# Two-layer modulated trunk: attention, convolution, pooling and gated feed-forward

A Trainium2 kernel in Tile, and a series of changes to it. Each change is traced through the code, then its result is given.

The kernel walks `ORDER`, one list of weight tiles for both layers: `load_to` brings tiles into the "raw" and "rawt" slots by DMA ahead of use. `split_to` turns each weight that `mm3` reads into an F32R pair, for most weights in the `NW` "hi" and "lo" slots, and `mm3` sums three TensorE products per pair into PSUM. Modulation comes either from TensorE (`ad0`, `ada`) or from VectorE reductions (`adt`), which `take` puts in `due` and `run_due` issues between matmuls. Residual rows live in `xres`: `norm` normalises them, the closures from `scaled` apply gain, `ALPHA` and offset, and `evict` adds the gated product. Tile derives semaphores and slot waits from tile accesses; `tc.keep_in_program_order` and the load dependencies fix some orders further.

## The inputs

The reference program's inputs, by name, type and shape:

~~~text
x: float32 [1, 256, 1024]
c: float32 [1, 1024]
ctx: float32 [1, 256, 1024]
c_ctx: float32 [1024]
w_ada: float32 [2, 1024, 6144]
b_ada: float32 [2, 6144]
w_in: float32 [2, 1024, 7680]
b_in: float32 [2, 7680]
q_gain: float32 [2, 128]
k_gain: float32 [2, 128]
conv_dw_w: float32 [2, 31, 1024]
conv_dw_b: float32 [2, 1024]
conv_ln_g: float32 [2, 1024]
conv_ln_b: float32 [2, 1024]
conv_pw_w: float32 [2, 1024, 1024]
conv_pw_b: float32 [2, 1024]
pool_w: float32 [2, 4, 256, 256]
pool_scale: float32 [2, 1024]
w_out: float32 [2, 1024, 1024]
b_out: float32 [2, 1024]
ln1_g: float32 [2, 1024]
ln1_b: float32 [2, 1024]
ln2_g: float32 [2, 1024]
ln2_b: float32 [2, 1024]
w_up: float32 [2, 1024, 5632]
ffn_dw_w: float32 [2, 3, 2816]
ffn_dw_b: float32 [2, 2816]
w_down: float32 [2, 2816, 1024]
~~~

## The kernel

This version passes the check below. Parts that the changes do not touch are left out, as marked.

~~~python
from contextlib import ExitStack
import concourse.bass as bass
import concourse.tile as tile
from concourse import mybir
from concourse._compat import with_exitstack
F32 = mybir.dt.float32
F32R = mybir.dt.float32r
AF = mybir.ActivationFunctionType
ALU = mybir.AluOpType
AX = mybir.AxisListType
P = 128
DEPTH = 2
D = 1024
KT = 8
SEQ = 256
NTOK = 512
NH = 8
HD = 128
DFF = 2816
FT = 22
KTAPS = 31
Q_END, K_END, V_END = 1024, 1280, 1536
CONV_END, POOL_END = 3584, 4608
ALPHA = float((2 * DEPTH) ** 0.25)
LN_EPS = 1e-5
RMS_EPS = 1e-6
WINDOWS = (2, 4, 8, 16)
CH = 1024
NW = 5
NRAW = 5
NRAWT = 3
LA = 8
LA0 = 14
NCP = 6
NWARM = 16
LS = 3
NSLOT = 55
HOLD = 3
NFF = 3
S3 = (1, 0)
PV3 = (0, 0)
FLUSH = (13, 14)
LATER = 1
HEAD_AT = (0, 1, 2, 4, 5, 7, 9, 10)
MIX_AT = 4
GRP = 3
GATES = ((0, 2), (0, 5), (1, 2), (1, 5))
TAPS_LATER = 60
NTAPS = ((10, 6, 10, 1000), (12, 7, 11, 1000))
_VEC = [
    ("b_in", 60), ("b_ada", 48), ("dw_b", 8), ("cln_g", 8), ("cln_b", 8), ("pw_b", 8),
    ("pscale", 8), ("b_out", 8), ("ln1_g", 8), ("ln1_b", 8), ("ln2_g", 8), ("ln2_b", 8),
    ("fdw_b", 22), ("fdw_w", 66), ("dw_w", 248),
]
VOFF = {}
_o = 0
for _n, _w in _VEC:
    VOFF[_n] = _o
    _o += _w
NV = _o
_ADA = {(0, "mix"): ((0, 2),), (0, "up"): ((0, 5),), (1, "conv"): ((1, 2),), (1, "up"): ((1, 5),)}
_ADT = {(0, "mix"): ((0, 4), (0, 3)), (0, "up"): ((1, 1),), (0, "down"): ((1, 0), (1, 4), (1, 3))}
PRE = [("conv", 1, j, h) for j in range(8) for h in range(2)] + [("kv", 1, k) for k in range(4)]
PRE += [("q", 1, c, k) for c in range(2) for k in range(4)]
PRE += [(b, 1, j) for b in ("g0", "g2", "pool") for j in range(3)]
SPARE = [("wout", 1, k) for k in range(KT - HOLD, KT)] + [("down", 1, k) for k in range(FT - 8, FT - 5)]
def _spread(main, extra):
    res, n = [], 0
    for i, x in enumerate(main):
        res.append(x)
        while n < len(extra) and n * len(main) < (i + 1) * len(extra):
            res.append(extra[n])
            n += 1
    return res
def weight_order(l):
    o = [("conv", l, j, h) for j in range(8) for h in range(2)]
    o += [("kv", l, k2) for k2 in range(4)]
    o += [("q", l, c, k2) for c in range(2) for k2 in range(4)]
    for n in range(16):
        b, i = (("g0", "g2", "pool")[n % 3], n // 3) if n < 12 else ("g1", n - 12)
        o += [(b, l, 2 * i), (b, l, 2 * i + 1)]
        if n >= MIX_AT and (n - MIX_AT) % 3 == 0 and n - MIX_AT < 12:
            o.append(("plw", l, (n - MIX_AT) // 3))
    o += [("pw", l, c) for c in range(8)]
    ada = {
        ph: [("ada", a, m, k) for a, m in _ADA.get((l, ph), ()) for k in range(KT)] for ph in ("mix", "conv", "up")
    }
    adt = {ph: [("adt", a, m, c) for a, m in _ADT.get((l, ph), ()) for c in range(KT)] for ph in ("mix", "up", "down")}
    o = o[:GRP] + ada["conv"] + o[GRP:20] + _spread(o[20:], _spread(ada["mix"], adt["mix"]) if l == 0 else [])
    o += [("wout", 0, h, p) for h in range(2) for p in range(4)] if l == 0 else [("wout", 1, k) for k in range(KT)]
    up = [("up", l, j, h) for j in range(FT) for h in range(2)]
    o += up[:GRP] + ada["up"] + _spread(up[GRP:], _spread([("pre",) + it for it in PRE if l == 0], adt["up"]))
    if l == 0:
        down = [("down", 0, h, p) for h in range(2) for p in range(FT // 2)]
        o += _spread(down[:-HOLD - 2], adt["down"]) + down[-HOLD - 2:]
    else:
        o += [("down", 1, k) for k in range(FT)]
    return o
def full_order():
    first = [[("ad0", 0, q, k) for k in range(KT)] for q in range(4)]
    xs = [[("x", 0, 2 * q), ("x", 0, 2 * q + 1)] for q in range(4)]
    o = weight_order(0)
    conv = [x for x in o if x[0] == "conv"][:NCP]
    res = first[0] + xs[0] + conv[:2] + first[1][:4] + conv[2:3] + first[1][4:] + conv[3:4] + xs[1]
    res += first[2][:4] + conv[4:5] + first[2][4:] + conv[5:6] + xs[2] + xs[3] + first[3]
    return res + [x for x in o if x not in conv] + weight_order(1)
ORDER = full_order()
def width(it):
    if it[0] in ("x", "pre"):
        return 0
    if it[0] in ("plw", "ad0"):
        return 512
    return 1024
SUMMED = [it for it in weight_order(0) if it[0] in ("g0", "g1", "g2", "pool", "plw", "pw")]
SUMMED = [it for i, it in enumerate(SUMMED) if i % 2]
OFFSET, _o = {}, 0
for _it in ORDER:
    OFFSET[_it] = _o
    _o += P * width(_it)
NWST = _o
OFFSET.update((("pre",) + it, OFFSET[it]) for it in PRE)
@with_exitstack
def trunk(ctx: ExitStack, tc: tile.TileContext, xT, xn, cT, crow, wst, vec, brow, grow, rows, bgate, rope, icnt, ident, out):
    nc = tc.nc
    V, A, G, PE, SP = nc.vector, nc.scalar, nc.gpsimd, nc.tensor, nc.sync
    const = ctx.enter_context(tc.tile_pool(name="const", bufs=1))
    wp = ctx.enter_context(tc.tile_pool(name="wp", bufs=NW))
    sp = ctx.enter_context(tc.tile_pool(name="sp", bufs=1))
    st = ctx.enter_context(tc.tile_pool(name="st", bufs=4))
    dp = ctx.enter_context(tc.tile_pool(name="dp", bufs=1, space=bass.MemoryType.DRAM))
    pmm = ctx.enter_context(tc.tile_pool(name="pmm", bufs=4, space=bass.MemoryType.PSUM))
    pax = ctx.enter_context(tc.tile_pool(name="pax", bufs=3, space=bass.MemoryType.PSUM))
    pad = ctx.enter_context(tc.tile_pool(name="pad", bufs=1, space=bass.MemoryType.PSUM))
    cnt = [0]
    def uid(name):
        cnt[0] += 1
        return f"{name}{cnt[0]}"
    def S(dt=F32, name="s"):
        return sp.tile([P, 512], dt, tag="s", name=uid(name), bufs=NSLOT)
    halves = {}
    def ST(T, dt=F32, name="s"):
        if T > SEQ:
            return S(dt, name)
        if (name, dt) in halves:
            return halves.pop((name, dt))[:, SEQ:]
        t = S(dt, name)
        halves[name, dt] = t
        return t[:, :SEQ]
    strict = [True]
    def pin(ins):
        return tc.keep_in_program_order(ins) if strict else ins
    def mmb():
        return pmm.tile([P, 512], F32, tag="mm", name=uid("mm"))
    def aux():
        return pax.tile([P, 512], F32, tag="ax", name=uid("ax"))
    def sm(w, name, bufs=None):
        return st.tile([P, w], F32, tag=f"sm_{name}", name=uid(name), bufs=bufs)
    ID = const.tile([P, P], F32, name="ID")
    ct = const.tile([P, KT, 2], F32, name="ct")
    A.dma_start(ct, cT.rearrange("p (k s) -> p k s", s=2))
    A.dma_start(ID, ident)
    vt = [const.tile([P, NV], F32, name=f"vt{l}") for l in range(DEPTH)]
    A.dma_start(vt[0], vec[0])
    ic = const.tile([P, 4, 2, 8], F32, name="ic")
    mhalf = const.tile([P, 4], F32, name="mhalf")
    V.memset(mhalf, -0.5)
    def col(l, name, j, n=1):
        o = VOFF[name] + j
        return vt[l][:, o:o + n]
    loads = []
    def load(dst, src, behind=True):
        i = SP.dma_start(dst, src).ins
        if behind and loads:
            tc.add_manual_dep(
                i, loads[-1].name, mybir.DependencyInfo(mybir.DependencyClass.NoSync, mybir.DependencyReason.DATA),
                reason="order of loads",
            )
        loads.append(i)
    raw, split = {}, {}
    bias_of = {}
# ... lines 181 to 185 left out
    def side(i):
        return sides[0] - LA <= i <= sides[-1]
    scr = {}
    ahead = [([j for j in others if j > i] + [len(ORDER) - 1] * LS)[LS - 1] for i in range(len(ORDER))]
    def load_to(i):
        while nxt["load"] <= min(i, len(ORDER) - 1):
# ... lines 192 to 208 left out
            if it[0] in ("adt", "pre") or (not side(nxt["load"]) and nxt["load"] % (NRAW + NRAWT) >= NRAW):
                t = wp.tile([P, CH], F32, tag="rawt", name=f"rawt{nxt['load']}", bufs=NRAWT)
            else:
                t = wp.tile([P, CH], F32, tag="raw", name=f"raw{nxt['load']}", bufs=NRAW)
# ... lines 213 to 215 left out
    def split_to(i):
        while nxt["split"] <= min(i, len(ORDER) - 1):
# ... lines 218 to 232 left out
            hi = wp.tile([P, CH], F32R, tag="hi", name=f"hi{n}")
            lo = wp.tile([P, CH], F32R, tag="lo", name=f"lo{n}")
# ... lines 235 to 244 left out
    def take(it):
        while True:
            i = nxt["use"]
            nxt["use"] += 1
            load_to(i + (LA0 if strict else LA))
            split_to(i if strict or only else ahead[i])
            if ORDER[i][0] not in ("ada", "adt", "pre") and unfinished:
                unfinished[0][0] -= 1
                if not unfinished[0][0]:
                    unfinished.pop(0)[1]()
            if ORDER[i] == it:
                return raw.pop(it) if it[0] == "ad0" else split.pop(it)
            if ORDER[i][0] == "ada":
                ada(*ORDER[i][1:])
            elif ORDER[i][0] in ("adt", "pre"):
                due.append(ORDER[i])
    def take_ada():
        while ORDER[nxt["use"]][0] in ("ada", "adt", "pre"):
            i = nxt["use"]
            nxt["use"] += 1
            load_to(i + LA)
            if ORDER[i][0] == "ada":
                ada(*ORDER[i][1:])
            else:
                due.append(ORDER[i])
        while unfinished:
            unfinished.pop(0)[1]()
    def split_on():
        only.clear()
        split_to(ahead[nxt["use"] - 1])
    sc = const.tile([P, KT, 32], F32, name="sc")
    V.memset(sc, 0.0)
    A.activation(sc[:, :, 0:2], ct, AF.Silu)
    mods = {}
    ada_ps = {}
    gate_row = {}
    def row_tiles(src, name):
        res = []
        for h in range(2):
            res.append(S(name=name))
            load(res[h], src[:, h * 512:(h + 1) * 512].to_broadcast([P, 512]), False)
        return res
    def param_row(l, i):
        n = l * 5 + i
        return row_tiles(rows[n:n + 1, :], "prow")
    unfinished = []
    due = []
    def ada(l, m, k):
        w = raw.pop(("ada", l, m, k))
        if k == 0:
            ada_ps[l, m] = pad.tile([P, 256], F32, tag="ad", name=uid("ad"))
        ps = ada_ps[l, m]
        for j in range(4):
            PE.matmul(
                ps[32 * j:32 * j + 32, :], sc[:, k, :], w[:, j * 256:(j + 1) * 256], start=(k == 0), stop=(k == KT - 1),
            )
        if k == KT - 1:
            del ada_ps[l, m]
            row = sm(256, "adarow", bufs=1)
            if (l, m) in GATES:
                V.tensor_tensor(row, ps, bias_of.pop((l, m))[:, :256], op=ALU.add)
                gate_row[l, m] = dp.tile([2, D], F32, name=uid("grow"))
                for s in range(1 if l else 2):
                    load(
                        gate_row[l, m][s:s + 1, :].rearrange("o (j x) -> (o j) x", j=4),
                        row.rearrange("(j q) x -> j q x", q=32)[:, s, :], False,
                    )
            else:
                V.tensor_copy(row, ps)
                unfinished.append([3, lambda: ada_end(l, m, row)])
    cb = const.tile([P, 2, D], F32, name="cb")
    prod = const.tile([P, D], F32, name="prod")
    def adt(l, m, c):
        w = raw.pop(("adt", l, m, c))
        n = 2 if l == 0 or m < 2 else 1
        if c == 0:
            mods[l, m] = const.tile([P, KT, 2], F32, name=f"mod{l}_{m}")
            if n == 1:
                G.memset(mods[l, m], 0.0)
        for s in range(n):
            tc.keep_in_program_order(V.tensor_tensor_reduce(
                prod, w, cb[:, s], 1.0, col(l, "b_ada", m * 8 + c), ALU.mult, ALU.add, mods[l, m][:, c, s:s + 1],
            ))
    def run_due(n):
        for _ in range(min(n, len(due))):
            it = due.pop(0)
            (adt if it[0] == "adt" else pre)(*it[1:])
    def pre(*it):
        r = raw.pop(("pre",) + it)
        hi = wp.tile([P, CH], F32R, tag="hi", name=uid("prehi"))
        A.activation(hi, r, AF.Copy)
        lo = r.bitcast(F32R)
        tc.keep_in_program_order(V.tensor_tensor(lo, r, hi.bitcast(F32), op=ALU.subtract))
        scr[it] = dp.tile([P, CH], F32, name=uid("scr"))
        load(scr[it], r, False)
    def ada_end(l, m, row):
        pt = aux()
        for b in range(2):
            PE.transpose(pt[:, b * P:(b + 1) * P], row[:, b * P:(b + 1) * P], ID)
        mt = const.tile([P, KT, 2], F32, name=f"mod{l}_{m}")
        V.tensor_tensor(
            mt.rearrange("p (j b) s -> p b j s", b=2),
            pt[:, :256].rearrange("p (b j x) -> p b j x", b=2, j=4)[:, :, :, 0:2],
            col(l, "b_ada", m * 8, 8).rearrange("p (j b) -> p b j", b=2).unsqueeze(3).to_broadcast([P, 2, 4, 2]),
            op=ALU.add,
        )
        mods[l, m] = mt
    def bc2(c):
        return c.unsqueeze(2).to_broadcast([P, KT, 2])
    def mm3(ps, pairs, first=True, last=True):
        n = len(pairs)
        for i, ((lh, ll), (rh, rl)) in enumerate(pairs):
            pin(PE.matmul(ps, lh, rh, start=(first and i == 0), stop=False))
            pin(PE.matmul(ps, lh, rl, start=False, stop=False))
            pin(PE.matmul(ps, ll, rh, start=False, stop=(last and i == n - 1)))
    def part(hl, a, b):
        if isinstance(hl[0], tuple):
            return tuple(x[a // 512][:, a % 512:a % 512 + b - a] for x in hl)
        return hl[0][:, a:b], hl[1][:, a:b]
    def lo_of(src, hi, T, name="l"):
        lo = ST(T, F32R, name + "lo")
        V.tensor_tensor(lo[:, :T], src[:, :T], hi[:, :T].bitcast(F32), op=ALU.subtract)
        return lo
    def hilo(src, T, name="x"):
        hi = ST(T, F32R, name + "hi")
        A.activation(hi[:, :T], src[:, :T], AF.Copy)
        return hi, lo_of(src, hi, T, name)
    def maybe_parts(split, src, T, name):
        if split:
            return hilo(src, T, name)
        t = ST(T, name=name)
        A.activation(t[:, :T], src[:, :T], AF.Copy)
        return t
    def mm_maybe(ps, pairs):
        n = len(pairs)
        if isinstance(pairs[0][0][0], tuple):
            mm3(ps, [(part(*x), part(*y)) for x, y in pairs])
        else:
            for i, ((x, a, b), (y, c, d)) in enumerate(pairs):
                PE.matmul(ps, x[:, a:b], y[:, c:d], start=(i == 0), stop=(i == n - 1))
    def v3(t, ns):
        return t[:, :ns * SEQ].rearrange("p (s t) -> p s t", s=ns)
    def half(s):
        return slice(s * SEQ, (s + 1) * SEQ)
    def mmB(w, src, T, ps=None, s=None):
        ps = mmb() if ps is None else ps
        a, b = (0, T) if s is None else (s * SEQ, (s + 1) * SEQ)
        mm3(ps[:, a:b], [(part(w, k * P, (k + 1) * P), part(src[k], a, b)) for k in range(len(src))])
        return ps
    def mm_by_k(its, src, ks, T, s=None):
        a, b = (0, T) if s is None else (s * SEQ, (s + 1) * SEQ)
        for k in ks:
            for w, ps in its:
                mm3(ps[:, a:b], [(part(w, k * P, (k + 1) * P), part(src[k], a, b))], first=(k == 0), last=(k == KT - 1))
    class Norm:
        def __init__(self):
            self.nat, self.stats = {}, {}
        def feed(self, i, s, pair):
# ... lines 403 to 410 left out
            for tt in range(2):
                if (s, tt) not in self.stats:
                    self.stats[s, tt] = st.tile([P, 4, 6], F32, tag="bst", name=uid("bst"), bufs=5)
# ... lines 414 to 437 left out
        def back(self, i, s):
            a = aux()
            for c2 in range(2):
                for tt in range(2):
                    o = tt * 256 + c2 * P
                    PE.transpose(a[:, c2 * 256 + tt * P:c2 * 256 + (tt + 1) * P], self.nat[i, s][:, o:o + P], ID)
            return a
    class Residual:
        def __init__(self, gates, res):
            self.gates, self.res, self.stats, self.mv = gates, res, {}, {}
        def evict(self, tt, h, ps):
            t, x = S(name="tg"), self.res[tt][h]
            V.tensor_tensor(t, ps, self.gates[tt // 2][h], op=ALU.mult)
            V.tensor_tensor(x, t, x, op=ALU.add)
            if tt not in self.stats:
                self.stats[tt] = st.tile([P, 4, 6], F32, tag="bst", name=uid("bst"), bufs=5)
            V.bn_stats(self.stats[tt][:, h, :], x)
        def moments(self, tt):
            mv = sm(2, "mv")
            V.bn_aggr(mv, self.stats[tt][:, 0:2, :].rearrange("p a b -> p (a b)"))
            ve, rs = sm(1, "ve"), sm(1, "lrs")
            V.tensor_scalar(ve, mv[:, 1:2], LN_EPS, None, op0=ALU.add)
            G.tensor_tensor(rs, ve, mhalf[:, :1], op=ALU.pow)
            return mv, rs
        def norm(self, tt):
            mv, rs = self.moments(tt)
            nm = sm(1, "nm")
            V.scalar_tensor_tensor(nm, mv[:, 0:1], -1.0, rs, op0=ALU.mult, op1=ALU.mult)
            a, b = self.res[tt]
            V.tensor_scalar(a, a, mv[:, 0:1], rs, op0=ALU.subtract, op1=ALU.mult)
            A.activation(b, b, AF.Identity, scale=rs, bias=nm)
# ... lines 469 to 477 left out
        def modulated(self, s, sA, sB, hs, T):
            for i in range(4):
                a = self.back(i, s)
                for c2 in range(2):
                    c = 2 * i + c2
                    if c not in hs:
                        hs[c] = ST(T, F32R, "hh"), ST(T, F32R, "hl")
                    hh, hl = hs[c]
                    src = a[:, half(c2)]
                    A.activation(hh[:, half(s)], src, AF.Identity, scale=sA[:, c, s:s + 1], bias=sB[:, c, s:s + 1])
                    t = ST(SEQ, name="h32")
                    V.tensor_scalar(
                        t[:, :SEQ], src, sA[:, c, s:s + 1], sB[:, c, s:s + 1], op0=ALU.mult, op1=ALU.add,
                    )
                    V.tensor_tensor(hl[:, half(s)], t[:, :SEQ], hh[:, half(s)].bitcast(F32), op=ALU.subtract)
        def scaled(self, tts, g, b):
            def one(x, h):
                tc.keep_in_program_order(V.scalar_tensor_tensor(x, x, ALPHA, g[h], op0=ALU.mult, op1=ALU.mult))
                tc.keep_in_program_order(V.tensor_tensor(x, x, b[h], op=ALU.add))
            return [lambda x=self.res[tt][h], h=h: one(x, h) for tt in tts for h in range(2)]
    def affine(l, name, shift, scale, tag):
        sA = const.tile([P, KT, 2], F32, name=f"sA{tag}")
        sB = const.tile([P, KT, 2], F32, name=f"sB{tag}")
        V.tensor_scalar(sA, scale, 1.0, None, op0=ALU.add)
        V.tensor_tensor(sB, sA, bc2(col(l, name + "_b", 0, 8)), op=ALU.mult)
        V.tensor_tensor(sB, sB, shift, op=ALU.add)
        V.tensor_tensor(sA, sA, bc2(col(l, name + "_g", 0, 8)), op=ALU.mult)
        return sA, sB
    def gate_tiles(l, m):
        return [row_tiles(gate_row[l, m][s:s + 1, :], "gate") for s in range(1 if l else 2)]
    def token_products(l, kind, src, r, between, after):
        nk = len(src)
        def mm(ps, k, tt, w, o):
            mm3(ps, [(part(src[k], tt * P, (tt + 1) * P), part(w, o, o + 512))], first=(k == 0), last=(k == nk - 1))
        if l == 0:
            for h in range(2):
                pss = [mmb() for _ in range(4)]
                its = [(kind, 0, h, p) for p in range(nk // 2)]
                n = len(its) - (HOLD if h else 1)
                for p in range(n):
                    w = take(its[p])
                    for tt in range(4):
                        for x in range(2):
                            mm(pss[tt], 2 * p + x, tt, w, x * 512)
                    run_due(2)
                ws = [take(it) for it in its[n:]]
                for tt in range(4):
                    for p, w in zip(range(n, len(its)), ws):
                        for x in range(2):
                            mm(pss[tt], 2 * p + x, tt, w, x * 512)
                    r.evict(tt, h, pss[tt])
                    if h:
                        r.norm(tt)
                        if tt == 1:
                            between()
        else:
            pss = [[mmb() for _ in range(2)] for _ in range(2)]
            its = [(kind, 1, k) for k in range(nk)]
            n = nk - (HOLD if kind == "wout" else 8)
            for k in range(n):
                w = take(its[k])
                for tt in range(2):
                    for h in range(2):
                        mm(pss[tt][h], k, tt, w, h * 512)
            ws = [take(it) for it in its[n:]]
            for tt in range(2):
                for h in range(2):
                    for k, w in zip(range(n, nk), ws):
                        mm(pss[tt][h], k, tt, w, h * 512)
                    r.evict(tt, h, pss[tt][h])
                after(tt)
    for m in range(2):
        mods[0, m] = const.tile([P, KT, 2], F32, name=f"mod0_{m}")
    one_p = const.tile([P, KT, 2], F32, name="one_p")
# ... lines 552 to 554 left out
    def ad0(q, ks):
        for k in ks:
            w = take(("ad0", 0, q, k))
            if k == 0:
                ad0_ps[q] = pad.tile([P, 256], F32, tag="ad", name=uid("ad"))
            for j in range(4):
                pin(PE.matmul(
                    ad0_ps[q][32 * j:32 * j + 32, :P], sc[:, k, :], w[:, j * P:(j + 1) * P], start=(k == 0), stop=(k == KT - 1),
                ))
    def ad0_end(q):
# ... lines 565 to 575 left out
        pin(V.tensor_scalar(one_p[:, hk, :], mods[0, 1][:, hk, :], 1.0, None, op0=ALU.add))
    def scaled(q):
        for k in (2 * q, 2 * q + 1):
            hi, h32, lo = S(F32R, name="hi"), S(name="h32"), S(F32R, name="xlo")
            for s in range(2):
                sh, sl = mods[0, 0][:, k, s:s + 1], one_p[:, k, s:s + 1]
                pin(A.activation(hi[:, half(s)], xr[k][:, half(s)], AF.Identity, scale=sl, bias=sh))
                pin(V.tensor_scalar(h32[:, half(s)], xr[k][:, half(s)], sl, sh, op0=ALU.mult, op1=ALU.add))
            pin(V.tensor_tensor(lo, h32, hi.bitcast(F32), op=ALU.subtract))
            hT.append((hi, lo))
    def conv_take(*ns):
        for n in ns:
            it = ("conv", 0, n // 2, n % 2)
            convpre[it] = take(it), mmb() if n < 4 else aux()
    def conv_mm(q, *ns):
        mm_by_k([convpre["conv", 0, n // 2, n % 2] for n in ns], hT, (2 * q, 2 * q + 1), NTOK)
# ... lines 592 to 629 left out
    for l in range(DEPTH):
        last = l == DEPTH - 1
        ns = 1 if last else 2
        T = ns * SEQ
        nt = T // P
        mixctx = ExitStack()
        mp = mixctx.enter_context(tc.tile_pool(name=f"mix{l}", bufs=1))
        bg = []
        def run_bg(phase):
            with tc.high_priority(offset=-TAPS_LATER):
                for _ in range(min(NTAPS[l][phase], len(bg))):
                    bg.pop(0)()
# ... lines 642 to 644 left out
            def first():
                H[j] = ST(T, name="H")
                A.activation(
                    H[j][:, :T], gl[j][:, :T], AF.Identity, scale=col(l, "dw_w", 15 * 8 + j), bias=col(l, "dw_b", j),
                )
            def tap(k):
                d = k - 15
                a, b = max(0, -d), min(SEQ, SEQ - d)
                h, g = v3(H[j], ns), v3(gl[j], ns)
                V.scalar_tensor_tensor(
                    h[:, :, a:b], g[:, :, a + d:b + d], col(l, "dw_w", k * 8 + j), h[:, :, a:b], op0=ALU.mult, op1=ALU.add,
                )
# ... lines 657 to 661 left out
        def cfeed(j):
            for s in range(ns):
                cln.feed(j // 2, s, (H[j - 1], H[j]))
# ... lines 665 to 667 left out
        for j in range(8):
# ... lines 669 to 682 left out
            if j == 3:
                gr = mp.tile([P, 4, P], F32, name="gr")
# ... lines 685 to 687 left out
                gc = mp.tile([P, 2, 2, 2, P], F32, name="gc")
# ... lines 689 to 703 left out
        def natural(its, boff, nts):
            bq = mp.tile([P, 512], F32, tag="bq", name=uid("bq"), bufs=1)
# ... lines 706 to 717 left out
            return pss, bq
        def squares(sb, n, bufs=None):
            sq = S(name="sq")
            ss = sm(4, "ss")
            for i in range(n):
                A.activation(sq[:, i * HD:(i + 1) * HD], sb[:, i * HD:(i + 1) * HD], AF.Square, accum_out=ss[:, i:i + 1])
            return ss
# ... lines 725 to 768 left out
        def q_transpose(hs, qrot):
            for h in hs:
                pt = aux()
                for t in range(nt):
                    PE.transpose(pt[:, t * P:(t + 1) * P], qrot[t][:, (h % 4) * P:(h % 4 + 1) * P], ID)
                qT[h] = maybe_parts(S3[l], pt, T, "qT")
# ... lines 775 to 810 left out
        def softmax(p, ps_s, r):
            mx, nb, rs, ri = sm(1, "mx"), sm(1, "nb"), sm(1, "rs"), sm(1, "ri")
            V.tensor_reduce(mx, ps_s, axis=AX.X, op=ALU.max, negate=True)
            V.tensor_tensor(nb, mx, r, op=ALU.mult)
            A.activation(p, ps_s, AF.Exp, scale=r, bias=nb, accum_out=rs)
            V.reciprocal(ri, rs)
            A.activation(p, p, AF.Copy, scale=ri)
        def attn_probs(h):
# ... lines 819 to 821 left out
            for qt in range(2):
                r = rq[h // 4, qt][:, hh:hh + 1]
                s_ps = aux()
                mm_maybe(s_ps, [((qT[h], qt * P, (qt + 1) * P), (kT[kv], 0, 512))])
                p = S(name="p")
                softmax(p, s_ps, r)
                res[qt] = (p, 0, (0, 1, 2, 3))
            if not last:
                s_ps = aux()
                p = S(name="p")
                for q2 in range(2):
# ... lines 833 to 837 left out
        def attn_turn(ps_):
            pts = []
            for s in range(ns):
                for k2 in range(2 if s == 0 else 1):
                    t_ps = aux()
                    for kt in range(2):
                        for q2 in range(2):
                            p, c0, kts = ps_[2 * s + q2]
                            o = c0 + (2 * k2 + kt) * P
                            PE.transpose(t_ps[:, kt * 256 + q2 * P:kt * 256 + (q2 + 1) * P], p[:, o:o + P], ID)
                    pts.append((s, kts[2 * k2:2 * k2 + 2], maybe_parts(PV3[l], t_ps, 512, "pT")))
            return pts
        def attn_out(h, pts):
            kv = h // 4
            o = aux()
            for s in range(ns):
                mm_maybe(o[:, half(s)], [
                    ((vnat[kt // 2], (kt % 2) * 256 + kv * P, (kt % 2) * 256 + (kv + 1) * P), (pt, n * 256, n * 256 + 256))
                    for s2, kts, pt in pts if s2 == s for n, kt in enumerate(kts)
                ])
            m = ST(T, name="m")
            V.tensor_tensor(m[:, :T], o[:, :T], gate.pop((0, h))[:, :T], op=ALU.mult)
            mt[h] = m
        mt = {}
        gate = {}
        cT_ = []
        def conv_out(i):
            a = [cln.back(i, s) for s in range(ns)]
            for c2 in range(2):
                c = 2 * i + c2
                hi, sf = ST(T, F32R, "ch"), ST(T, name="cs")
                for t in (hi, sf):
                    for s in range(ns):
                        A.activation(
                            t[:, half(s)], a[s][:, half(c2)], AF.Silu, scale=col(l, "cln_g", c), bias=col(l, "cln_b", c),
                        )
                cT_.append((hi, lo_of(sf, hi, T, "c")))
        def gates(b, c):
            gate_end(b, c, mmB(take((f"g{b}", l, c)), hT, T))
        def gate_end(b, c, ps):
            g = ST(T, name=f"g{b}")
            A.activation(g[:, :T], ps[:, :T], AF.Sigmoid, bias=col(l, "b_in", 36 + 8 * b + c))
            gate[b, c] = g
        def madd(c, src):
            V.tensor_tensor(mt[c][:, :T], mt[c][:, :T], src[:, :T], op=ALU.add)
        def pooled(g):
            w = 2 << g
            res = []
            for c2 in range(2):
                ps = mmB(take(("pool", l, 2 * g + c2)), hT, T)
                u = mp.tile([P, 2, 272], F32, tag="pu", name=uid("pu"), bufs=2)
                V.memset(u[:, :ns, 0:8], 0.0)
                V.memset(u[:, :ns, 264:272], 0.0)
                A.activation(u[:, :ns, 8:264], v3(ps, ns), AF.Identity, bias=col(l, "b_in", 28 + 2 * g + c2))
                cur = u
                for lev in range(g + 1):
                    a = 1 << lev
                    nx = mp.tile([P, 2, 272], F32, tag="pl", name=uid("pl"), bufs=3)
                    lo, hi = a, 272 - (a if lev else 0)
                    sh0, sh1 = (-1, 0) if lev == 0 else (-a // 2, a // 2)
                    V.tensor_tensor(
                        nx[:, :ns, lo:hi], cur[:, :ns, lo + sh0:hi + sh0], cur[:, :ns, lo + sh1:hi + sh1], op=ALU.add,
                    )
                    cur = nx
# ... lines 902 to 905 left out
                for s in range(ns):
# ... lines 907 to 909 left out
                    V.tensor_tensor(oe, oe, ue, op=ALU.subtract)
                res.append(hilo(o, T, "po"))
            return res
        def mixed(g, pl):
            w = take(("plw", l, g))
            for c2 in range(2):
# ... lines 916 to 922 left out
                V.scalar_tensor_tensor(
                    t[:, :T], ps[:, :T], col(l, "pscale", c), gate.pop((2, c))[:, :T], op0=ALU.mult, op1=ALU.mult,
                )
                madd(c, t)
        state, pls = {}, {}
        for n in range(16):
            if pend and n > 1:
                q_transpose(*pend.pop(0))
            i, b = (n // 3, (0, 2, "pool")[n % 3]) if n < 12 else (n - 12, 1)
            if b == "pool":
                pls[i] = pooled(i)
            elif n < 15:
                gates(b, 2 * i)
                gates(b, 2 * i + 1)
            else:
                gates(b, 2 * i)
                for s in range(ns):
                    cln.norm(s)
# ... lines 941 to 943 left out
            for h in range(NH):
                at = HEAD_AT[h]
                if n == at + 2:
                    attn_out(h, state.pop(h))
                elif n == at + 1:
                    state[h] = attn_turn(state[h])
                elif n == at:
                    state[h] = attn_probs(h)
            if n >= MIX_AT and (n - MIX_AT) % 3 == 0 and n - MIX_AT < 12:
                mixed((n - MIX_AT) // 3, pls.pop((n - MIX_AT) // 3))
            run_due(2)
            run_bg(2 if n < FLUSH[l] else 3)
        for i in range(len(cT_) // 2, 4):
            conv_out(i)
        gate_end(1, 7, last_gate)
        mT = []
        if l == 0:
            xres = [[], [], [], []]
        its = [(take(("pw", l, c)), mmb()) for c in range(GRP)]
        mm_by_k(its, cT_, range(KT), T)
        todo = []
        if l == 1:
            gates, ob = gate_tiles(l, 2), param_row(l, 0)
            g, b = param_row(0, 3), param_row(0, 4)
        for c in range(8):
            ps = its[c][1] if c < GRP else mmB(take(("pw", l, c)), cT_, T)
            if l == 0:
                xres[c // 2].append(S(name="x"))
                load(xres[c // 2][-1], xn[c // 2 * P:(c // 2 + 1) * P, c % 2 * 512:(c % 2 + 1) * 512], False)
            t = ST(T, name="pwo")
            V.scalar_tensor_tensor(
                t[:, :T], ps[:, :T], col(l, "pw_b", c), gate.pop((1, c))[:, :T], op0=ALU.add, op1=ALU.mult,
            )
            madd(c, t)
            mT.append(hilo(mt[c], T, "m"))
            run_due(len(due))
            if l == 1 and c == GRP:
                for h in range(2):
                    V.tensor_tensor(ob[h], gates[0][h], ob[h], op=ALU.mult)
                    V.scalar_tensor_tensor(b[h], b[h], ALPHA, ob[h], op0=ALU.mult, op1=ALU.add)
                todo = r.scaled((0, 1), g, b)
            elif todo:
                todo.pop(0)()
        mixctx.close()
        if l == 0:
            gates, ob = gate_tiles(l, 2), param_row(l, 0)
            for s in range(2):
                for h in range(2):
                    t = S(name="gb")
                    V.tensor_tensor(t, gates[s][h], ob[h], op=ALU.mult)
                    for tt in (2 * s, 2 * s + 1):
                        x = xres[tt][h]
                        V.scalar_tensor_tensor(x, x, ALPHA, t, op0=ALU.mult, op1=ALU.add)
        else:
            assert not todo
        while unfinished:
            unfinished.pop(0)[1]()
        aff = affine(l, "ln1", mods[l, 3], mods[l, 4], f"m{l}")
        r = Residual(gates, xres)
        hs = {}
        up = [(j, h) for j in range(2) for h in range(2)][:GRP]
        if ns == 2:
            token_products(l, "wout", mT, r, lambda: None, None)
            only.append(1)
            r.modulated(0, *aff, hs, T)
            ws = [take(("up", l, j, h)) for j, h in up]
            take_ada()
            its = [(w, mmb()) for w in ws]
            hT2 = [hs[k] for k in range(KT)]
            mm_by_k(its, hT2, range(KT), T, 0)
            r.modulated(1, *aff, hs, T)
            split_on()
            mm_by_k(its, hT2, range(KT), T, 1)
        else:
            token_products(l, "wout", mT, r, None, r.norm)
            only.append(1)
            ws = [take(("up", l, j, h)) for j, h in up]
            take_ada()
            r.modulated(0, *aff, hs, T)
            split_on()
            hT2 = [hs[k] for k in range(KT)]
            its = [(w, mmb()) for w in ws]
            mm_by_k(its, hT2, range(KT), T)
        upps = {x: ps for x, (_, ps) in zip(up, its)}
        g, b = param_row(l, 1), param_row(l, 2)
        todo = [lambda h=h: V.tensor_scalar(b[h], b[h], ALPHA, None, op0=ALU.mult) for h in range(2)]
        todo += r.scaled(range(nt), g, b)
        ffctx = ExitStack()
        fp = ffctx.enter_context(tc.tile_pool(name=f"ff{l}", bufs=1))
        act = {}
        for j in range(FT):
            pa = upps.get((j, 0)) or mmB(take(("up", l, j, 0)), hT2, T)
            run_due(1)
            pu = upps.get((j, 1)) or mmB(take(("up", l, j, 1)), hT2, T)
            acc = fp.tile([P, 512], F32, tag="acc", name=uid("acc"), bufs=3)
            A.activation(
                acc[:, :T], pa[:, :T], AF.Identity, scale=col(l, "fdw_w", FT + j), bias=col(l, "fdw_b", j),
            )
            a3, p3 = v3(acc, ns), v3(pa, ns)
            V.scalar_tensor_tensor(
                a3[:, :, 1:], p3[:, :, :-1], col(l, "fdw_w", j), a3[:, :, 1:], op0=ALU.mult, op1=ALU.add,
            )
            V.scalar_tensor_tensor(
                a3[:, :, :-1], p3[:, :, 1:], col(l, "fdw_w", 2 * FT + j), a3[:, :, :-1], op0=ALU.mult, op1=ALU.add,
            )
            run_due(1)
            if j >= 2 and todo:
                todo.pop(0)()
            A.activation(acc[:, :T], acc[:, :T], AF.Silu)
            V.tensor_tensor(acc[:, :T], acc[:, :T], pu[:, :T], op=ALU.mult)
            if j < NFF and not last:
                hi = fp.tile([P, 512], F32R, tag="ah", name=uid("ah"), bufs=NFF)
                lo = fp.tile([P, 512], F32R, tag="al", name=uid("al"), bufs=NFF)
            else:
                hi, lo = ST(T, F32R, "ah"), ST(T, F32R, "al")
            A.activation(hi[:, :T], acc[:, :T], AF.Copy)
            V.tensor_tensor(lo[:, :T], acc[:, :T], hi[:, :T].bitcast(F32), op=ALU.subtract)
            act[j] = (hi, lo)
            run_due(2)
        r = Residual(gate_tiles(l, 5), xres)
        acts = [act[j] for j in range(FT)]
        if not last:
            hs = {}
            def between():
                pass
            token_products(l, "down", acts, r, between, None)
            run_due(len(due))
            aff = affine(l, "ln2", mods[1, 0], mods[1, 1], "n")
            convpre = {}
            only.append(1)
            for j in range(GRP):
                it = ("conv", 1, j // 2, j % 2)
                convpre[it] = take(it), None
            take_ada()
            r.modulated(0, *aff, hs, NTOK)
            split_on()
            hT = [hs[k] for k in range(KT)]
            later.append(lambda r=r, aff=aff, hs=hs: r.modulated(1, *aff, hs, NTOK))
        else:
            g, b = param_row(1, 3), param_row(1, 4)
            def finish(tt):
                mv, rs = r.moments(tt)
                for h in range(2):
                    t, o = S(name="tg"), S(name="o")
                    V.scalar_tensor_tensor(t, xres[tt][h], mv[:, 0:1], g[h], op0=ALU.subtract, op1=ALU.mult)
                    V.scalar_tensor_tensor(o, t, rs, b[h], op0=ALU.mult, op1=ALU.add)
                    (SP, A)[h].dma_start(out[tt * P:(tt + 1) * P, h * 512:(h + 1) * 512], o)
            token_products(l, "down", acts, r, None, finish)
        ffctx.close()
def _tiles(w):
    import numpy as np
    k, n = w.shape
    return np.ascontiguousarray(w.reshape(k // P, P, n).transpose(1, 0, 2)).reshape(P, -1)
def _lay_out(inp):
# ... lines 1098 to 1102 left out
    x = np.concatenate([a["x"][0], a["ctx"][0]], axis=0)
    xT = np.ascontiguousarray(x.T.reshape(KT, P, NTOK))
    c2 = np.stack([a["c"][0], a["c_ctx"]], axis=1)
    cT = np.ascontiguousarray(c2.reshape(KT, P, 2).transpose(1, 0, 2)).reshape(P, 2 * KT)
    wst = []
    for it in ORDER:
# ... lines 1109 to 1111 left out
        if kind == "ad0":
            w = a["w_ada"][l][P * it[3]:P * (it[3] + 1)]
            w = np.concatenate([w[:, D * m + 256 * it[2]:D * m + 256 * (it[2] + 1)] for m in (1, 0)], axis=1)
        elif kind == "ada":
            w = a["w_ada"][l][P * it[3]:P * (it[3] + 1), D * it[2]:D * (it[2] + 1)]
        elif kind == "adt":
            w = np.ascontiguousarray(a["w_ada"][l][:, D * it[2] + P * it[3]:D * it[2] + P * (it[3] + 1)].T)
        elif kind == "plw":
            w = a["pool_w"][l, it[2]]
        elif kind == "pw":
            w = a["conv_pw_w"][l][:, P * it[2]:P * (it[2] + 1)]
        elif kind in ("wout", "down"):
            w = a["w_out" if kind == "wout" else "w_down"][l]
            w = w[256 * it[3]:256 * (it[3] + 1), 512 * it[2]:512 * (it[2] + 1)] if l == 0 else w[P * it[2]:P * (it[2] + 1)]
        elif kind == "up":
            o = it[3] * DFF + it[2] * P
            w = a["w_up"][l][:, o:o + P]
        else:
# ... lines 1130 to 1133 left out
            else:
                o = {"conv": V_END, "pool": CONV_END, "g0": POOL_END, "g1": POOL_END + D, "g2": POOL_END + 2 * D}[kind]
                o += it[2] * P + (it[3] * D if kind == "conv" else 0)
                w = win[:, o:o + P]
        wst.append(_tiles(w).reshape(-1))
    def cols(v):
        return np.ascontiguousarray(v.reshape(-1, P).T)
# ... lines 1141 to 1163 left out
    C = np.concatenate([co, co], axis=1)
# ... lines 1165 to 1174 left out
def kernel(**inputs):
# ... lines 1176 to 1180 left out
    for name, arr in _lay_out(inputs).items():
        arr = np.ascontiguousarray(arr)
        arrays[f"in_{name}"] = arr
        args.append(nc.dram_tensor(f"in_{name}", arr.shape, mybir.dt.from_np(arr.dtype), kind="ExternalInput").ap())
    args.append(nc.dram_tensor("out_x", (SEQ, D), F32, kind="ExternalOutput").ap())
# ... lines 1186 to 1190 left out
~~~

## The check

Each version is built for the chip and then run in the instruction-level simulator with its race detector on. The run must end, and the outputs must be finite and agree with the reference within bounds. A version can fail by a data race (a PSUM bank conflict among them), a semaphore race, a deadlock, NaN or inf, wrong values, a read of memory that it has not written, or a refusal by the build. The simulator fills memory that was never written with NaN and refuses most reads of bytes that still belong to an earlier tile. Tile gives a tile its slot at its first write; tiles of one tag take their slots in the order in which the code first writes them, while other ready work may be reordered; a deadlock over slots is found when the kernel is built.

## Change 1, to the kernel above

~~~diff
--- before.py
+++ after.py
@@ -44,9 +44,9 @@
 HEAD_AT = (0, 1, 2, 4, 5, 7, 9, 10)
 MIX_AT = 4
 GRP = 3
-GATES = ((0, 2), (0, 5), (1, 2), (1, 5))
+GATES = ((0, 5), (1, 2), (1, 5))
 TAPS_LATER = 60
-NTAPS = ((10, 6, 10, 1000), (12, 7, 11, 1000))
+NTAPS = ((11, 6, 10, 1000), (12, 7, 11, 1000))
 _VEC = [
     ("b_in", 60), ("b_ada", 48), ("dw_b", 8), ("cln_g", 8), ("cln_b", 8), ("pw_b", 8),
     ("pscale", 8), ("b_out", 8), ("ln1_g", 8), ("ln1_b", 8), ("ln2_g", 8), ("ln2_b", 8),
@@ -58,11 +58,10 @@
     VOFF[_n] = _o
     _o += _w
 NV = _o
-_ADA = {(0, "mix"): ((0, 2),), (0, "up"): ((0, 5),), (1, "conv"): ((1, 2),), (1, "up"): ((1, 5),)}
-_ADT = {(0, "mix"): ((0, 4), (0, 3)), (0, "up"): ((1, 1),), (0, "down"): ((1, 0), (1, 4), (1, 3))}
+_ADA = { (0, "up"): ((0, 5),), (1, "conv"): ((1, 2),), (1, "up"): ((1, 5),)}
+_ADT = {(0, "mix"): ((0, 2), (0, 4), (0, 3)), (0, "up"): ((1, 1),), (0, "down"): ((1, 0), (1, 4), (1, 3))}
 PRE = [("conv", 1, j, h) for j in range(8) for h in range(2)] + [("kv", 1, k) for k in range(4)]
 PRE += [("q", 1, c, k) for c in range(2) for k in range(4)]
-PRE += [(b, 1, j) for b in ("g0", "g2", "pool") for j in range(3)]
 SPARE = [("wout", 1, k) for k in range(KT - HOLD, KT)] + [("down", 1, k) for k in range(FT - 8, FT - 5)]
 def _spread(main, extra):
     res, n = [], 0
@@ -86,7 +85,7 @@
         ph: [("ada", a, m, k) for a, m in _ADA.get((l, ph), ()) for k in range(KT)] for ph in ("mix", "conv", "up")
     }
     adt = {ph: [("adt", a, m, c) for a, m in _ADT.get((l, ph), ()) for c in range(KT)] for ph in ("mix", "up", "down")}
-    o = o[:GRP] + ada["conv"] + o[GRP:20] + _spread(o[20:], _spread(ada["mix"], adt["mix"]) if l == 0 else [])
+    o = o[:GRP] + ada["conv"] + o[GRP:20] + _spread(o[20:], adt["mix"])
     o += [("wout", 0, h, p) for h in range(2) for p in range(4)] if l == 0 else [("wout", 1, k) for k in range(KT)]
     up = [("up", l, j, h) for j in range(FT) for h in range(2)]
     o += up[:GRP] + ada["up"] + _spread(up[GRP:], _spread([("pre",) + it for it in PRE if l == 0], adt["up"]))
@@ -112,7 +111,6 @@
         return 512
     return 1024
 SUMMED = [it for it in weight_order(0) if it[0] in ("g0", "g1", "g2", "pool", "plw", "pw")]
-SUMMED = [it for i, it in enumerate(SUMMED) if i % 2]
 OFFSET, _o = {}, 0
 for _it in ORDER:
     OFFSET[_it] = _o
@@ -325,6 +323,17 @@
             tc.keep_in_program_order(V.tensor_tensor_reduce(
                 prod, w, cb[:, s], 1.0, col(l, "b_ada", m * 8 + c), ALU.mult, ALU.add, mods[l, m][:, c, s:s + 1],
             ))
+    def rows_of(l, m):
+        pt = aux()
+        PE.transpose(pt[:2 * KT, :P], mods[l, m].rearrange("p k s -> p (k s)"), ID)
+        row = sm(256, "adarow", bufs=1)
+        V.tensor_copy(row[:2 * KT, :P], pt[:2 * KT, :P])
+        gate_row[l, m] = dp.tile([2, D], F32, name=uid("grow"))
+        for s in range(2):
+            load(
+                gate_row[l, m][s:s + 1, :].rearrange("o (k x) -> (o k) x", k=KT),
+                row[:2 * KT, :P].rearrange("(k s) x -> k s x", s=2)[:, s, :], False,
+            )
     def run_due(n):
         for _ in range(min(n, len(due))):
             it = due.pop(0)
@@ -874,6 +883,7 @@
                 cT_.append((hi, lo_of(sf, hi, T, "c")))
         def gates(b, c):
             gate_end(b, c, mmB(take((f"g{b}", l, c)), hT, T))
+            run_due(2)
         def gate_end(b, c, ps):
             g = ST(T, name=f"g{b}")
             A.activation(g[:, :T], ps[:, :T], AF.Sigmoid, bias=col(l, "b_in", 36 + 8 * b + c))
@@ -885,6 +895,7 @@
             res = []
             for c2 in range(2):
                 ps = mmB(take(("pool", l, 2 * g + c2)), hT, T)
+                run_due(2)
                 u = mp.tile([P, 2, 272], F32, tag="pu", name=uid("pu"), bufs=2)
                 V.memset(u[:, :ns, 0:8], 0.0)
                 V.memset(u[:, :ns, 264:272], 0.0)
@@ -977,6 +988,8 @@
             madd(c, t)
             mT.append(hilo(mt[c], T, "m"))
             run_due(len(due))
+            if l == 0 and c == 1:
+                rows_of(0, 2)
             if l == 1 and c == GRP:
                 for h in range(2):
                     V.tensor_tensor(ob[h], gates[0][h], ob[h], op=ALU.mult)
@@ -1020,20 +1033,19 @@
             ws = [take(("up", l, j, h)) for j, h in up]
             take_ada()
             r.modulated(0, *aff, hs, T)
-            split_on()
             hT2 = [hs[k] for k in range(KT)]
             its = [(w, mmb()) for w in ws]
             mm_by_k(its, hT2, range(KT), T)
         upps = {x: ps for x, (_, ps) in zip(up, its)}
         g, b = param_row(l, 1), param_row(l, 2)
-        todo = [lambda h=h: V.tensor_scalar(b[h], b[h], ALPHA, None, op0=ALU.mult) for h in range(2)]
-        todo += r.scaled(range(nt), g, b)
+        for h in range(2):
+            V.tensor_scalar(b[h], b[h], ALPHA, None, op0=ALU.mult)
+        r.scaled(range(nt), g, b)
         ffctx = ExitStack()
         fp = ffctx.enter_context(tc.tile_pool(name=f"ff{l}", bufs=1))
         act = {}
         for j in range(FT):
             pa = upps.get((j, 0)) or mmB(take(("up", l, j, 0)), hT2, T)
-            run_due(1)
             pu = upps.get((j, 1)) or mmB(take(("up", l, j, 1)), hT2, T)
             acc = fp.tile([P, 512], F32, tag="acc", name=uid("acc"), bufs=3)
             A.activation(
@@ -1047,8 +1059,6 @@
                 a3[:, :, :-1], p3[:, :, 1:], col(l, "fdw_w", 2 * FT + j), a3[:, :, :-1], op0=ALU.mult, op1=ALU.add,
             )
             run_due(1)
-            if j >= 2 and todo:
-                todo.pop(0)()
             A.activation(acc[:, :T], acc[:, :T], AF.Silu)
             V.tensor_tensor(acc[:, :T], acc[:, :T], pu[:, :T], op=ALU.mult)
             if j < NFF and not last:
@@ -1070,13 +1080,11 @@
             run_due(len(due))
             aff = affine(l, "ln2", mods[1, 0], mods[1, 1], "n")
             convpre = {}
-            only.append(1)
             for j in range(GRP):
                 it = ("conv", 1, j // 2, j % 2)
                 convpre[it] = take(it), None
             take_ada()
             r.modulated(0, *aff, hs, NTOK)
-            split_on()
             hT = [hs[k] for k in range(KT)]
             later.append(lambda r=r, aff=aff, hs=hs: r.modulated(1, *aff, hs, NTOK))
         else:
~~~

The change computes gate (0, 2) through adt and rows_of, shortens PRE, widens SUMMED, and edits run_due, todo, only and split_on calls. Two things are to be checked: whether the operations built by r.scaled run on every xres tile before the down product's r.evict, and whether split_to finds free "hi" and "lo" slots while the first GRP weights are held.

`scaled` does no arithmetic itself: the two VectorE operations sit in `one`, and the last line returns a list of lambdas that call it. The changed line `r.scaled(range(nt), g, b)` drops that list, and `todo.pop(0)()` is gone from the up loop. So 8 closures in layer 0 and 4 in layer 1 never run. Each `xres` tile still holds what `norm` left, mean subtracted and scaled by `rs`, when `evict` of the down product computes `V.tensor_tensor(x, t, x, op=ALU.add)`. The gain row times `ALPHA` = 4 ** 0.25 and the offset row are missing; `b[h]` is multiplied by `ALPHA`, but nothing reads it.

Without `only`, the first conv weights split up to `ahead[i]`: 3 held and at most `LS` = 3 more against `NW` = 5. In layer 1 the missing `split_on()` leaves `only` set, so weights split at their own `take`. Either way a split runs earlier or later with the same contents.

The residual therefore enters both down sums unscaled, and the output is wrong.

Verdict: it gives wrong values.

Result: the version gave wrong values.

~~~text
output 0 (1, 256, 1024): relative error 7.308e-02 (under 2e-2 is asked for); farthest at (0, 188, 2): -0.30060386657714844 for 0.38210269808769226
~~~

## Change 2, to the kernel above

~~~diff
--- before.py
+++ after.py
@@ -44,9 +44,9 @@
 HEAD_AT = (0, 1, 2, 4, 5, 7, 9, 10)
 MIX_AT = 4
 GRP = 3
-GATES = ((0, 2), (0, 5), (1, 2), (1, 5))
+GATES = ((0, 5), (1, 2), (1, 5))
 TAPS_LATER = 60
-NTAPS = ((10, 6, 10, 1000), (12, 7, 11, 1000))
+NTAPS = ((11, 6, 10, 1000), (12, 7, 11, 1000))
 _VEC = [
     ("b_in", 60), ("b_ada", 48), ("dw_b", 8), ("cln_g", 8), ("cln_b", 8), ("pw_b", 8),
     ("pscale", 8), ("b_out", 8), ("ln1_g", 8), ("ln1_b", 8), ("ln2_g", 8), ("ln2_b", 8),
@@ -58,11 +58,10 @@
     VOFF[_n] = _o
     _o += _w
 NV = _o
-_ADA = {(0, "mix"): ((0, 2),), (0, "up"): ((0, 5),), (1, "conv"): ((1, 2),), (1, "up"): ((1, 5),)}
-_ADT = {(0, "mix"): ((0, 4), (0, 3)), (0, "up"): ((1, 1),), (0, "down"): ((1, 0), (1, 4), (1, 3))}
+_ADA = { (0, "up"): ((0, 5),), (1, "conv"): ((1, 2),), (1, "up"): ((1, 5),)}
+_ADT = {(0, "mix"): ((0, 2), (0, 4), (0, 3)), (0, "up"): ((1, 1),), (0, "down"): ((1, 0), (1, 4), (1, 3))}
 PRE = [("conv", 1, j, h) for j in range(8) for h in range(2)] + [("kv", 1, k) for k in range(4)]
 PRE += [("q", 1, c, k) for c in range(2) for k in range(4)]
-PRE += [(b, 1, j) for b in ("g0", "g2", "pool") for j in range(3)]
 SPARE = [("wout", 1, k) for k in range(KT - HOLD, KT)] + [("down", 1, k) for k in range(FT - 8, FT - 5)]
 def _spread(main, extra):
     res, n = [], 0
@@ -86,7 +85,7 @@
         ph: [("ada", a, m, k) for a, m in _ADA.get((l, ph), ()) for k in range(KT)] for ph in ("mix", "conv", "up")
     }
     adt = {ph: [("adt", a, m, c) for a, m in _ADT.get((l, ph), ()) for c in range(KT)] for ph in ("mix", "up", "down")}
-    o = o[:GRP] + ada["conv"] + o[GRP:20] + _spread(o[20:], _spread(ada["mix"], adt["mix"]) if l == 0 else [])
+    o = o[:GRP] + ada["conv"] + o[GRP:20] + _spread(o[20:], adt["mix"])
     o += [("wout", 0, h, p) for h in range(2) for p in range(4)] if l == 0 else [("wout", 1, k) for k in range(KT)]
     up = [("up", l, j, h) for j in range(FT) for h in range(2)]
     o += up[:GRP] + ada["up"] + _spread(up[GRP:], _spread([("pre",) + it for it in PRE if l == 0], adt["up"]))
@@ -112,7 +111,6 @@
         return 512
     return 1024
 SUMMED = [it for it in weight_order(0) if it[0] in ("g0", "g1", "g2", "pool", "plw", "pw")]
-SUMMED = [it for i, it in enumerate(SUMMED) if i % 2]
 OFFSET, _o = {}, 0
 for _it in ORDER:
     OFFSET[_it] = _o
@@ -325,6 +323,17 @@
             tc.keep_in_program_order(V.tensor_tensor_reduce(
                 prod, w, cb[:, s], 1.0, col(l, "b_ada", m * 8 + c), ALU.mult, ALU.add, mods[l, m][:, c, s:s + 1],
             ))
+    def rows_of(l, m):
+        pt = aux()
+        PE.transpose(pt[:2 * KT, :P], mods[l, m].rearrange("p k s -> p (k s)"), ID)
+        row = sm(256, "adarow", bufs=1)
+        V.tensor_copy(row[:2 * KT, :P], pt[:2 * KT, :P])
+        gate_row[l, m] = dp.tile([2, D], F32, name=uid("grow"))
+        for s in range(2):
+            load(
+                gate_row[l, m][s:s + 1, :].rearrange("o (k x) -> (o k) x", k=KT),
+                row[:2 * KT, :P].rearrange("(k s) x -> k s x", s=2)[:, s, :], False,
+            )
     def run_due(n):
         for _ in range(min(n, len(due))):
             it = due.pop(0)
@@ -874,6 +883,7 @@
                 cT_.append((hi, lo_of(sf, hi, T, "c")))
         def gates(b, c):
             gate_end(b, c, mmB(take((f"g{b}", l, c)), hT, T))
+            run_due(2)
         def gate_end(b, c, ps):
             g = ST(T, name=f"g{b}")
             A.activation(g[:, :T], ps[:, :T], AF.Sigmoid, bias=col(l, "b_in", 36 + 8 * b + c))
@@ -885,6 +895,7 @@
             res = []
             for c2 in range(2):
                 ps = mmB(take(("pool", l, 2 * g + c2)), hT, T)
+                run_due(2)
                 u = mp.tile([P, 2, 272], F32, tag="pu", name=uid("pu"), bufs=2)
                 V.memset(u[:, :ns, 0:8], 0.0)
                 V.memset(u[:, :ns, 264:272], 0.0)
@@ -977,6 +988,8 @@
             madd(c, t)
             mT.append(hilo(mt[c], T, "m"))
             run_due(len(due))
+            if l == 0 and c == 1:
+                rows_of(0, 2)
             if l == 1 and c == GRP:
                 for h in range(2):
                     V.tensor_tensor(ob[h], gates[0][h], ob[h], op=ALU.mult)
@@ -1033,7 +1046,6 @@
         act = {}
         for j in range(FT):
             pa = upps.get((j, 0)) or mmB(take(("up", l, j, 0)), hT2, T)
-            run_due(1)
             pu = upps.get((j, 1)) or mmB(take(("up", l, j, 1)), hT2, T)
             acc = fp.tile([P, 512], F32, tag="acc", name=uid("acc"), bufs=3)
             A.activation(
~~~

The change moves gate (0, 2) from ada to adt, builds its gate_row in rows_of, shortens PRE, widens SUMMED and adjusts run_due and NTAPS. Two things are to be checked: whether all eight columns of mods[0, 2] are written before rows_of transposes them, and whether gate_row[0, 2] holds each sequence's gate in the column order that gate_tiles reads.

The `adt` list of layer 0's mix part now starts with (0, 2), c = 0 to 7. `_spread` puts 24 entries among the 52 weights of `o[20:]`, so the eighth follows the sixteenth weight, `("g0", 0, 3)`, well ahead of every pw weight. `due` is emptied from the front, and `run_due(len(due))` stands directly before `if l == 0 and c == 1:`. All eight calls, two columns each since `n` is 2 for l == 0, are traced before `rows_of(0, 2)`, and the transpose reads that same tile, so Tile orders it after the 16 column writes.

For `adt`, `_lay_out` transposes w_ada columns D·m + P·c onward, so partition x of column (c, s) is feature 128·c + x. The transpose puts it in row 2·c + s. `[:, s, :]` picks rows s, s + 2, …, and `"o (k x) -> (o k) x"` writes row k to columns 128·k onward. Partitions are stepped in the first dimension only, as the Trainium skill's "DMA: Bandwidth & Descriptors" requires. `gate_tiles` reads halves of that natural order, through a tracked DRAM tile.

Verdict: it passes the check.

Result: the version passed the check.

## Change 3, on top of change 2

~~~diff
--- before.py
+++ after.py
@@ -1008,7 +1008,11 @@
                         x = xres[tt][h]
                         V.scalar_tensor_tensor(x, x, ALPHA, t, op0=ALU.mult, op1=ALU.add)
         else:
-            assert not todo
+            g, b = param_row(0, 3), param_row(0, 4)
+            for h in range(2):
+                V.tensor_tensor(ob[h], gates[0][h], ob[h], op=ALU.mult)
+                V.scalar_tensor_tensor(b[h], b[h], ALPHA, ob[h], op0=ALU.mult, op1=ALU.add)
+            r.scaled((0, 1), g, b)
         while unfinished:
             unfinished.pop(0)[1]()
         aff = affine(l, "ln1", mods[l, 3], mods[l, 4], f"m{l}")
@@ -1017,7 +1021,6 @@
         up = [(j, h) for j in range(2) for h in range(2)][:GRP]
         if ns == 2:
             token_products(l, "wout", mT, r, lambda: None, None)
-            only.append(1)
             r.modulated(0, *aff, hs, T)
             ws = [take(("up", l, j, h)) for j, h in up]
             take_ada()
@@ -1025,11 +1028,9 @@
             hT2 = [hs[k] for k in range(KT)]
             mm_by_k(its, hT2, range(KT), T, 0)
             r.modulated(1, *aff, hs, T)
-            split_on()
             mm_by_k(its, hT2, range(KT), T, 1)
         else:
             token_products(l, "wout", mT, r, None, r.norm)
-            only.append(1)
             ws = [take(("up", l, j, h)) for j, h in up]
             take_ada()
             r.modulated(0, *aff, hs, T)
~~~

The change replaces assert not todo with a second computation of ob, b and r.scaled in layer 1, and removes only.append before the up weights and one split_on. Two things are to be checked: whether split_to, running to ahead[i], can obtain "hi" and "lo" slots while GRP up weights are held, and whether xres takes its scaling and offset exactly once.

`take` calls `split_to(i if strict or only else ahead[i])`, and `ahead` reaches at most `LS` = 3 weights further. With the first `GRP` = 3 up weights held, "hi" and "lo" are each asked for at most 6 tiles against `NW` = 5. The sixth waits for the first up weight, whose last readers are the `mm_by_k` matmuls. They read `hT2`, written by `r.modulated` on ScalarE and VectorE without `tc.keep_in_program_order`, and write three of the four "mm" banks. None of these needs the sixth split, so the matmuls run and the slot comes free. In layer 1 the remaining `split_on()` only asks for the same reach.

The scaling of `xres` in layer 1 is set up at c = 3 of the pw loop, where `todo` gets four closures. c = 4 to 7 run one each, for tt 0 and 1 and both halves. The new block's `r.scaled((0, 1), g, b)` returns four more that nothing calls. Its second product in `ob` goes only into the new `b`, and the new `g` and `b` are rebound with no further reader. Every `xres` tile of tt 0 and 1 is scaled and offset once there.

Verdict: it passes the check.

Result: the version passed the check.

## Change 4, to the kernel above

~~~diff
--- before.py
+++ after.py
@@ -1026,14 +1026,14 @@
             mm_by_k(its, hT2, range(KT), T)
         upps = {x: ps for x, (_, ps) in zip(up, its)}
         g, b = param_row(l, 1), param_row(l, 2)
-        todo = [lambda h=h: V.tensor_scalar(b[h], b[h], ALPHA, None, op0=ALU.mult) for h in range(2)]
-        todo += r.scaled(range(nt), g, b)
+        for h in range(2):
+            V.tensor_scalar(b[h], b[h], ALPHA, None, op0=ALU.mult)
+        r.scaled(range(nt), g, b)
         ffctx = ExitStack()
         fp = ffctx.enter_context(tc.tile_pool(name=f"ff{l}", bufs=1))
         act = {}
         for j in range(FT):
             pa = upps.get((j, 0)) or mmB(take(("up", l, j, 0)), hT2, T)
-            run_due(1)
             pu = upps.get((j, 1)) or mmB(take(("up", l, j, 1)), hT2, T)
             acc = fp.tile([P, 512], F32, tag="acc", name=uid("acc"), bufs=3)
             A.activation(
@@ -1047,8 +1047,6 @@
                 a3[:, :, :-1], p3[:, :, 1:], col(l, "fdw_w", 2 * FT + j), a3[:, :, :-1], op0=ALU.mult, op1=ALU.add,
             )
             run_due(1)
-            if j >= 2 and todo:
-                todo.pop(0)()
             A.activation(acc[:, :T], acc[:, :T], AF.Silu)
             V.tensor_tensor(acc[:, :T], acc[:, :T], pu[:, :T], op=ALU.mult)
             if j < NFF and not last:
@@ -1070,13 +1068,11 @@
             run_due(len(due))
             aff = affine(l, "ln2", mods[1, 0], mods[1, 1], "n")
             convpre = {}
-            only.append(1)
             for j in range(GRP):
                 it = ("conv", 1, j // 2, j % 2)
                 convpre[it] = take(it), None
             take_ada()
             r.modulated(0, *aff, hs, NTOK)
-            split_on()
             hT = [hs[k] for k in range(KT)]
             later.append(lambda r=r, aff=aff, hs=hs: r.modulated(1, *aff, hs, NTOK))
         else:
~~~

The change calls r.scaled without keeping todo, drops one run_due from the up loop, and removes only.append and split_on before layer 1's first conv weights. Two things are to be checked: whether xres holds its ALPHA-scaled, offset value when the down product's r.evict adds to it, and whether splits running to ahead[i] find free "hi" and "lo" slots among NW.

After the wout product, `r.norm` leaves each `xres` tile as the normalised row. What must come next is in `one`: multiply by `ALPHA` and `g[h]`, then add `b[h]`. `scaled` only returns lambdas over `one`, and the changed line `r.scaled(range(nt), g, b)` stores them nowhere. With `todo.pop(0)()` removed from the up loop, none of the 4 × 2 closures of layer 0 or the 2 × 2 of layer 1 is called. The loop that scales `b[h]` by `ALPHA` runs, but its result has no reader. `evict` then adds the gated down product to the bare normalised row: the factor 4 ** 0.25, the gain and the offset are all absent.

Without `only`, the three conv weights are held while splits reach at most `LS` = 3 further, 6 tiles against `NW` = 5. A split without a slot waits for the conv matmuls, whose `hT` comes from `r.modulated`; waiting alters no number.

The wrong sum in layer 0 feeds layer 1, which repeats the omission before `finish` writes `out`, so the output disagrees with the reference.

Verdict: it gives wrong values.

Result: the version gave wrong values.

~~~text
output 0 (1, 256, 1024): relative error 7.308e-02 (under 2e-2 is asked for); farthest at (0, 188, 2): -0.30060428380966187 for 0.38210269808769226
~~~
